# A change to a kernel

A Trainium2 kernel in raw Bass. Each change is traced through the code before it is run; then its result is given, and at the end why.

## The inputs

From the reference program:

~~~python
D_MODEL = 1024
BATCH = 1
SEQ = 256
DEPTH = 2
NSA_HEADS = 8
NSA_GROUPS = 2
NSA_HPG = NSA_HEADS // NSA_GROUPS
NSA_DK = 64
NSA_DV = 64
CMP_BLOCK = 32
CMP_STRIDE = 16
SLC_BLOCK = 64
N_SELECT = 16
WINDOW = 512
MLA_HEADS = 8
MLA_NOPE = 64
MLA_ROPE = 32
MLA_V = 64
MLA_Q_RANK = 384
MLA_KV_RANK = 256
ROPE_THETA = 10000.0
D_FF = 2816
N_MOD = 9
Q_BLOCK = 128
NORM_EPS = 1e-6
IN_SPLITS = (
    NSA_HEADS * NSA_DK,
    NSA_GROUPS * NSA_DK,
    NSA_GROUPS * NSA_DV,
    NSA_GROUPS * NSA_DK,
    NSA_GROUPS * NSA_DV,
    NSA_GROUPS * NSA_DK,
    NSA_GROUPS * NSA_DV,
    3 * NSA_HEADS,
    MLA_Q_RANK,
    MLA_KV_RANK,
    MLA_ROPE,
    2 * D_MODEL,
)
IN_TOTAL = sum(IN_SPLITS)
N_MIXERS = 2
N_A_LAYERS = (DEPTH + 1) // 2
N_B_LAYERS = DEPTH // 2
RMS_EPS = 1e-6
LRU_WIDTH = D_MODEL
LRU_HEADS = 4
LRU_BLOCK = LRU_WIDTH // LRU_HEADS
CONV_WIDTH = 4
LRU_C = 8.0
RWKV_HEAD = 64
RWKV_HEADS = D_MODEL // RWKV_HEAD
DECAY_LORA = 64
AAA_LORA = 64
GATE_LORA = 128
def setup_inputs(seed=0):
    out = dict(first_inputs(seed))
    for name, value in second_inputs(seed + 1).items():
        if name != "x":
            out[name + "_2"] = value
    return out
def setup_inputs(seed=0):
    import zlib
    import numpy as np
    out = dict(_drawn_inputs(seed))
    spreads = {}
    factors = {'cmpk_pe': 3.374,
     'mla_q_norm': 8.0,
     'mla_kv_norm': 5.332,
     'a_conv_b_2': 2.81,
     'a_gate_b_2': 8.0,
     'b_w1_2': 8.0,
     'b_w2_2': 8.0,
     'b_a0_2': 2.907,
     'b_a1_2': 2.999,
     'b_a2_2': 3.08,
     'b_gn_b_2': 33.685,
     'a_b_in_2': 3.126,
     'b_gn_g_2': 2.667}
    for name, (base, spread) in spreads.items():
        noise = np.random.default_rng([zlib.crc32(name.encode()), seed]).standard_normal(out[name].shape)
        drawn = base * np.exp(spread * noise) if base else spread * noise
        out[name] = __import__('jax').numpy.asarray(drawn.astype(out[name].dtype))
    for name, factor in factors.items():
        out[name] = (out[name] * factor).astype(out[name].dtype)
    return out
~~~

## The kernel

This version passes the check below. Parts that the changes do not touch are left out, as marked.

~~~python
import numpy as np
import concourse.bass as bass
from concourse import mybir
from contextlib import ExitStack
F32 = mybir.dt.float32
F32R = mybir.dt.float32r
ALU = mybir.AluOpType
ACT = mybir.ActivationFunctionType
AX = mybir.AxisListType
P = 128
D = 1024
S = 256
KD = D // P
QT = S // P
DEPTH = 2
# ... lines 16 to 19 left out
GROUPS = 2
HPG = HEADS // GROUPS
# ... lines 22 to 26 left out
QH = NOPE + ROPE
# ... lines 28 to 45 left out
HEAP = 112 * 256
TILES = 8
CW = TILES * P
# ... lines 49 to 65 left out
    turn = np.zeros((P, S))
# ... lines 67 to 110 left out
class Halves:
# ... lines 112 to 114 left out
        return self.both[:, i]
# ... lines 116 to 122 stand in the diff
          "kk_a": "kk", "key_copied": "key_tok", "key_swapped": "key_tok", "exp_before": "exp_plus", "inv_t_copied": "y_inv"}
# ... lines 124 to 127 left out
def t_bank(n, q):
# ... lines 129 to 134 stand in the diff
    def __init__(self, nc, ctx, seen):
# ... lines 136 to 143 left out
    def did(self, name, key, also=(), by=1):
        kind = "bank_filled" if name.endswith("_raw") else SHARED.get(name, name)
        self.counts[kind] = self.counts.get(kind, 0) + by
        for event in ((name, key), *also):
            assert event not in self.events, event
            self.events[event] = (kind, self.counts[kind], self.taken)
        return self.sem(kind), by
    def of(self, name, key):
        if self.seen is None:
            return self.sem("first_writing"), 1
        sem, count, taken = self.seen[(name, key)]
        if (name, key) in self.events:
            taken = self.events[(name, key)][2]
        if not self.fixed:
            self.taken = max(self.taken, taken)
        return self.sem(sem), count
def program(nc, dram, out, seen, stream):
    ctx = ExitStack()
    with ctx:
        led = Ledger(nc, ctx, seen)
        did, of = led.did, led.of
        order = []
        kinds, split_no = [], {}
        def ahead(taken):
            free, taken = taken % 1 > 0, int(taken)
# ... lines 169 to 190 left out
        consts = sb("consts", [P, CONST_W])
# ... lines 192 to 197 stand in the diff
        nmax = sb("nmax", [P, 4, HPG])
# ... lines 199 to 205 left out
        heap = sb("heap", [P, HEAP])
        free = [0]
        def take(n):
            free[0] += n
            assert free[0] <= HEAP, free
            return heap[:, free[0] - n:free[0]]
# ... lines 212 to 226 left out
        latent_cols = take((KQ + KKV) * S)
        latent_n = latent_cols.rearrange("p (k t) -> p k t", t=S)
        cmp_prob_t = latent_cols[:, 0:GROUPS * HPG * P].rearrange("p (g j k q) -> p g j k q", g=GROUPS, j=HPG, k=1)
# ... lines 230 to 235 stand in the diff
        key_tok = take(QT * 2 * ROPE).rearrange("p (t c) -> p t c", t=QT)
        kcc = take(CMP_STRIDE)
# ... lines 238 to 243 stand in the diff
        gu = scores[:, :, :, :].rearrange("p a (b m) t -> p (a b) m t", m=2)
# ... lines 245 to 252 left out
        free[0] = 0
        slot = [tall() for _ in range(HEAP // (KD * S))]
        def slots(a, n, off=0):
            return heap[:, a * KD * S + off:a * KD * S + off + n]
        mem_n = slot[0]
        t_out, t_sq = slot[11], slot[12]
        UW = S + CONV - 1
        y_br = slot[1]
        u_pad = slots(2, KD * UW).rearrange("p (k t) -> p k t", t=UW)
        conv, rg, ig, decay, th, lru_b, lru_h = slot[4:11]
        conv_hl = halves("conv", 9 * KD * S)
# ... lines 264 to 270 stand in the diff
        up2 = slots(9, KD * S).rearrange("p (a m t) -> p a m t", m=2, t=S)
        def by_head(i, n=1):
            return slots(i, n * KD * S).rearrange("p (q h m t) -> p q h m t", q=QT, h=RH, m=n)
# ... lines 274 to 299 left out
        SUM_A, SUM_B, SUM_C, PART, SUM_X, ROOT, RSTD, RSTD_X, RX2, RX4 = range(10)
# ... lines 301 to 325 left out
        def vec(name, i=0, n=1):
            a = VEC_AT[name][0]
            return vecs[:, a + i:a + i + n]
# ... lines 329 to 335 left out
        def cols(b, w=S, at=0):
            return bank[:, b, at:at + w]
        ident, ones, eps = const("ident"), const("ones"), const("eps")
        UNITS, PV = [], []
# ... lines 340 to 368 left out
        ADA_FIRST = [seg * KD + k for k in range(KD) for seg in (1, 0)]
        slot_of = {}
        held = {}
        block = ctx.enter_context(nc.Block())
# ... lines 373 to 380 stand in the diff
                sp.dma_start(ring[:, n % RING, 0:w], dram[name][i][:, 0:w]).then_inc(
                    led.sem(f"weights_in_{n % RING}"), 16)
            for j in range(KD // 2):
                sp.wait_ge(*of("x_added", ((DEPTH - 1, 5), 2 * j + 1)))
                sp.dma_start(out[:, 2 * j:2 * j + 2, :], X[:, 2 * j:2 * j + 2, :]).then_inc(
                    *did("out_stored", j, by=16))
            sp.wait_ge(*of("out_stored", KD // 2 - 1))
        @block.tensor
        def _(pe):
            led.taken, led.fixed = 0, True
            readers = {}
            def refill(*banks):
                for b in banks:
                    for event in readers.pop(b, ()):
                        pe.wait_ge(*of(*event))
# ... lines 396 to 415 left out
            def arrived(name, i, w=CW):
                n = take_chunk(name, i, w, "whole")
                pe.wait_ge(led.sem(f"weights_in_{n % RING}"), 16 * (n // RING + 1))
                return ring[:, n % RING, 0:w], ("weights_used", n)
            def mm(o, w, r, first, last):
                return nc.tensor.matmul(o, w, r, start=first, stop=last)
            def hold(b, n):
                refill(b)
                for _ in range(n):
                    mm(cols(b, P), ident, ident, True, True)
            turn = [0]
            def next_bank(n=4):
                turn[0] += 1
                b = (turn[0] - 1) % n
                refill(b)
                return b
            def ada_take(chunks):
                for i in chunks:
                    slot_of[i] = take_chunk("w_ada", i, CW, "ada")
# ... lines 435 to 439 left out
            def squares_sum(n, k, kn, tts=range(QT)):
                if k == 0:
                    refill(4, 5)
                pe.wait_ge(*of("squares", (n, k)))
                src = sq if isinstance(n, int) else t_sq
                for t in tts:
                    mn = mm(bank[:, 4 + t, 0:1], src[:, k, t * P:(t + 1) * P], ones[:, 0:1],
                            k == 0, k == kn - 1)
# ... lines 448 to 472 stand in the diff
                        f = (KD - 1) * part
                        if n in JOINED:
                            hold(7, 2)
                        if part:
                            pe.wait_ge(*of(SUM_DONE[what], (n, f)))
                        else:
                            pe.wait_ge(*of("sum_added", (n, what, KD - 2)))
# ... lines 480 to 482 left out
                mn.then_inc(*did("square_sums", n))
                readers[4] = readers[5] = [("mix_sums", n)]
            def spread_two(n, n2):
                for m, which, b in ((n, RSTD, 6), (n2, RSTD_X, 7)):
# ... lines 487 to 492 stand in the diff
                        pe.wait_ge(*of("rroot", m))
                        for t in range(QT):
                            mn = mm(cols(b, P, t * P), mix_stat[:, which, t:t + 1].broadcast_to((P, P)), ident,
                                    True, True)
                        all_used()
                        mn.then_inc(*did("rstd", m))
                        readers[b] = [("rstd_read", m)]
# ... lines 500 to 505 stand in the diff
                w, *used = cut(name, i)
                b = next_bank() if b is None else b
                for k in range(KD):
                    mn = mm3(cols(b), w, k, [part[:, k, :] for part in x], k == 0, k == KD - 1)
                mn.then_inc(*did(*done, also=used))
                readers[b] = readers_of
                held[done] = b
            def project_wide(name, i, x, done, readers_of, b):
# ... lines 514 to 517 left out
                mn.then_inc(*did(*done, also=used))
                readers[b] = readers_of
            def project_wide_first(items, x, ready, after=()):
# ... lines 521 to 526 stand in the diff
                    for w, *used, done, readers_of, b in took:
                        mn = mm_wide(b, w, k, x, k, k == 0, k == KD - 1)
                        if k == KD - 1:
                            mn.then_inc(*did(*done, also=used))
# ... lines 531 to 546 left out
            def down(name, i0, x, kt, hidden, s, norm, reader="residual", ffn=None):
# ... lines 548 to 550 left out
                for f in range(KD):
                    ada_step(ffn, KF + f)
                    b = next_bank()
                    for k in range(kt):
# ... lines 555 to 569 left out
                        elif ends:
                            mn.then_inc(*did("chunk_used", (s, m), also=ends))
                    readers[b] = [(reader, (s, f))]
                    held["down_raw", (s, f)] = b
                if isinstance(norm, int) and norm < 6:
                    squares_of_two(norm)
                else:
                    if norm == (1, 1):
# ... lines 578 to 591 stand in the diff
# ... lines 592 to 601 left out
            def mix(l, s, norm, next_norm):
# ... lines 603 to 841 left out
                for c in range(4):
                    for name, x, first in (("w_a", oa_hl, 0), ("w_b", ob_hl, 2)):
# ... lines 844 to 848 left out
                        for e in range(2):
# ... lines 850 to 854 left out
                            mn.then_inc(*did(name + "_raw", (l, f), also=used if e else []))
# ... lines 856 to 876 stand in the diff
                            f = 2 * h + e
                            if f % 4 == 0:
                                w, *used = cut("a_gate_w", (g * KD + f) // 4)
# ... lines 880 to 896 left out
            def mem_key(i, f, b, k0, k1):
# ... lines 898 to 900 left out
                w, used = key_chunk[0]
                for k in range(k0, k1):
                    if (i, f) == (0, 0):
                        pe.wait_ge(*of("normed2", ("mem", k)))
                    mn = mm(cols(b), w[:, k * P:(k + 1) * P], mem_n[:, k, :], k == 0, k == KD - 1)
                if k1 == KD:
# ... lines 907 to 928 stand in the diff
# ... lines 929 to 931 left out
                for q in range(QT):
                    refill(4 + 2 * q, 5 + 2 * q)
                    for h in range(MH):
                        for k in range(2):
                            pe.wait_ge(*of("mem_q", (i, 2 * h + k)))
                            mn = mm(bank[:, 4 + 2 * q + h // 2, (h % 2) * S:(h % 2 + 1) * S],
                                    q2[:, 2 * h + k, q * P:(q + 1) * P], k2[:, 2 * h + k, :],
# ... lines 939 to 945 stand in the diff
                    for h in range(MH):
                        for k in range(QT):
                            c = (h % 2) * S + k * P
                            mn = nc.tensor.transpose(bank[:, 4 + 2 * q + h // 2, c:c + P],
                                                     sc2[:, q, h, k * P:(k + 1) * P], ident)
# ... lines 951 to 958 stand in the diff
                    pe.wait_ge(*of("mem_prob_t_b", (i, q)))
# ... lines 960 to 966 stand in the diff
                hold(7, 9)
# ... lines 968 to 1277 left out
        def _(dve):
# ... lines 1279 to 1281 left out
            def work_ahead(upto):
                led.fixed = True
                for n in range(worked[0], upto):
                    worked[0] = n + 1
                    if kinds[n] == "cut":
                        j = split_no[n]
                        dve.wait_ge(*of("weight_upper", j))
                        V.tensor_tensor(w_lo[:, n % RING, :], ring[:, n % RING, :],
                                        w_hi[:, j % SPLITS, :].bitcast(F32), ALU.subtract).then_inc(
                            *did("weight_lower", j))
# ... lines 1292 to 1298 stand in the diff
                        w = ring[:, n % RING, :]
                        V.tensor_tensor_reduce(w, w, c_rows[:, :], half, vec("b_ada", i), ALU.mult, ALU.add,
                                               mod[:, i:i + 1]).then_inc(
                            *did("ada_mod", i, also=[("weights_used", n)]))
                led.fixed = False
            def due(name, key):
                event = of(name, key)
                if not starting[0]:
                    work_ahead(ahead(int(led.taken)))
                return event
            def modulated(*chunks):
                for i in chunks:
                    work_ahead(slot_of[i] + 1)
                    dve.wait_ge(*of("ada_mod", i))
# ... lines 1313 to 1323 left out
            def rstd(n, w=QT):
                dve.wait_ge(*due("root", n))
                V.reciprocal(root[:, 2, 0:w], root[:, 1, 0:w]).then_inc(*did("rroot", n))
# ... lines 1327 to 1484 left out
            def step(ins, also=()):
                link[0] += 1
                ins.then_inc(*did("dve_chain", link[0], also=also))
                dve.wait_ge(*due("dve_chain", link[0]))
# ... lines 1489 to 1495 stand in the diff
            V.tensor_scalar(lam[:, 0, :], lam[:, 0, :], 0.0, None, ALU.max)
            V.tensor_tensor(lam[:, 3, :], vec("final_norm", 0, KD), vec("ln", 0, KD), ALU.mult).then_inc(
# ... lines 1498 to 1516 left out
                    V.scalar_tensor_tensor(mem_n[:, k, :], mem_n[:, k, :], vec("mem_norm", k), cols(4), ALU.mult,
                                           ALU.mult).then_inc(
                        *did("normed2", ("mem", k), also=[("rstd_read", "mem")] if k == KD - 1 else []))
# ... lines 1520 to 1617 left out
            def recurrent(i):
# ... lines 1619 to 1628 left out
                for k in range(KD):
# ... lines 1630 to 1635 left out
                    for tap in range(1, CONV):
                        step(V.scalar_tensor_tensor(conv[:, k, :], u_pad[:, k, tap:tap + S],
                                                    vec("conv_w", tap * KD + k), conv[:, k, :],
                                                    ALU.mult, ALU.add),
# ... lines 1640 to 1647 stand in the diff
                    V.tensor_tensor(ig[:, k, :], ig[:, k, :], conv[:, k, :], ALU.mult).then_inc(
                        *did("i_conv", k))
                for k in range(KD):
                    dve.wait_ge(*due("lru_tanh", k))
# ... lines 1652 to 1821 left out
                    V.tensor_tensor(of_heads(lak, n), ps[:, 1, 0], mask("before"), ALU.mult).then_inc(
                        *did("mats_part", (n, 0)))
# ... lines 1824 to 1916 left out
        def _(act):
# ... lines 1918 to 1920 left out
            def work_ahead(upto):
                led.fixed = True
                for n in range(worked[0], upto):
                    worked[0] = n + 1
                    if kinds[n] == "cut":
                        j = split_no[n]
                        act.wait_ge(led.sem(f"weights_in_{n % RING}"), 16 * (n // RING + 1))
                        if j >= SPLITS:
                            act.wait_ge(*of("cut_used", j - SPLITS))
                        A.activation(w_hi[:, j % SPLITS, :], ring[:, n % RING, :], ACT.Copy).then_inc(
                            *did("weight_upper", j))
                led.fixed = False
            def due(name, key):
                event = of(name, key)
                if not starting[0]:
                    work_ahead(ahead(led.taken))
                return event
# ... lines 1938 to 1945 left out
            def squares(n, ready):
# ... lines 1947 to 1952 left out
            def root_of(n, counts=(D,)):
                act.wait_ge(*due("square_sums", n))
                for c, cnt in enumerate(counts):
                    A.activation(root[:, 1, 2 * c:2 * c + 2], bank[:, 4:6, c], ACT.Sqrt, scale=1.0 / cnt, bias=eps
                                 ).then_inc(*did("root_part", (n, c), also=[("root", n)] * (c == len(counts) - 1)))
            def mix_root(n, what, ready):
# ... lines 1959 to 1966 stand in the diff
                    A.activation(xn[:, k, :], xn[:, k, :], ACT.Identity, bias=sh(k)).then_inc(
# ... lines 1968 to 1974 stand in the diff
                            act.wait_ge(*due("hidden_lower", (s, f - 4)))
                        b = pair_bank(2 * f)
                        A.activation(gu[:, f % 4], bank[:, b:b + 2, S:2 * S], ACT.Copy).then_inc(
                            *did("gate_up_half", (s, f)))
                    if s == 0 and f == 8:
                        act.dma_start(attn_consts, dram["attn_consts"]).then_inc(
                            *did("attn_consts_in", 0, by=16))
                        act.dma_start(w2[:, :, :], dram["w2"]).then_inc(*did("w2_in", 0, by=16))
# ... lines 1983 to 1986 left out
                    if f >= 2:
# ... lines 1988 to 1993 stand in the diff
                    A.activation(wk[:, i, :], cols(held["in_raw", (l, i)]), ACT.Square).then_inc(*did("squares", (("m", l), i)))
                for i in range(2, 4):
                    act.wait_ge(*due("in_raw", (l, 5 + i)))
                    A.activation(kv_t[:, i, :], cols(held["in_raw", (l, 5 + i)]), ACT.Copy).then_inc(*did("kv_attn", (l, i)))
                root_of(("m", l), (QRANK, KVRANK))
                for i in range(HPG):
                    act.wait_ge(*due("in_raw", (l, 9 + i)))
                    A.activation(q_t[:, i, :], cols(held["in_raw", (l, 9 + i)]), ACT.Copy, scale=DK ** -0.5).then_inc(
# ... lines 2002 to 2055 left out
                def out_t(i):
                    q, us = PV[i]
# ... lines 2058 to 2092 left out
                for part in range(1, len(GATE_PARTS)):
# ... lines 2094 to 2110 stand in the diff
                    shift(n, lambda k: mods(l, 3 * s3, k))
# ... lines 2112 to 2140 left out
            def recurrent(i):
                for f in LRU_ORDER:
                    if f >= KD:
                        evac("lru_in_raw", f, u_pad[:, f - KD, CONV - 1:], "lru_in", ACT.Identity,
                             bias=vec("b_in", f))
                        k = f - KD - 1
                        if k >= 0:
                            upper(conv_hl, k, conv[:, k, :], ("conv", k), ("conv_upper", k))
# ... lines 2149 to 2155 stand in the diff
                             bias=vec("gate_b", g * KD + f))
                act.wait_ge(*due("lam", 0))
                act.wait_ge(*due("lru_gate", (0, KD - 1)))
                for k in range(KD):
                    A.activation(decay[:, k, :], rg[:, k, :], ACT.Exp, scale=lam[:, 3, k:k + 1]).then_inc(
# ... lines 2161 to 2166 stand in the diff
                    A.activation(lru_b[:, k, :], lru_b[:, k, :], ACT.Sqrt).then_inc(*did("lru_mult", k))
# ... lines 2168 to 2172 left out
                mixed((i, 0), (i, 1), ln(i, 1), lambda f: vec("b_out", f))
            def keys(i, fs=range(KD)):
# ... lines 2175 to 2180 stand in the diff
                act.wait_ge(*due("rstd_x", (i, 2)))
                for q in range(QT):
                    act.wait_ge(*due("mem_neg_max", (i, q)))
                    for h in range(MH):
                        A.activation(sc2[:, q, h, :],
# ... lines 2186 to 2196 stand in the diff
                                 bank[:, 4 + 2 * q, :].rearrange("p (j k q) -> p j k q", j=2, k=2),
                                 ACT.Copy).then_inc(*did("mem_prob_t_a", (i, q)))
                for q in range(QT):
                    act.wait_ge(*due("mem_out_raw", (i, q)))
                    A.activation(o2_hl[0][:, :, q * P:(q + 1) * P],
                                 bank[:, 2 * q:2 * q + 2, :].rearrange("p b (f q) -> p (b f) q", f=4),
                                 ACT.Copy).then_inc(*did("mem_out_upper", (i, q)))
# ... lines 2204 to 2220 left out
            def delta_mixer(i):
                act.dma_start(delta_consts[:, :], dram["delta_consts"]).then_inc(
                    *did("delta_consts_in", 0, by=16))
                def part(j, k):
                    A.activation(xs_t[j][:, k, :], xn[:, k, :], ACT.Identity,
                                 scale=vecs[:, mu_rest + {3: 1, 4: 4, 5: 5}[j] * KD + k:][:, 0:1]).then_inc(
# ... lines 2227 to 2291 left out
            def delta_core():
# ... lines 2293 to 2311 left out
                for q in range(QT):
                    act.wait_ge(*due("pu_raw", q))
                    A.activation(head_units(q, 0), solved_banks(q, 0), ACT.Copy).then_inc(*did("pu_front", q))
                for cs, bs in (((0, 1), (0, 1)), ((2, 3), (6, 7))):
                    act.wait_ge(*due("own_raw", cs))
                    for c, b in zip(cs, bs):
                        A.activation(xn[:, :, c * CH:(c + 1) * CH],
# ... lines 2319 to 2325 stand in the diff
                due("rstd", n)
            def entered_upper(n, n2, gain):
                for k in range(KD):
# ... lines 2329 to 2331 left out
                    A.activation(xn_hl[0][:, k, :], X[:, k, :], ACT.Identity, scale=gain(k)).then_inc(
                        *did("normed_upper", (n2, k)))
                due("rstd", n)
# ... lines 2335 to 2343 stand in the diff
                else:
# ... lines 2345 to 2354 left out
        def _(pool):
# ... lines 2356 to 2363 left out
            def sums(n):
                for f in range(1, KD - 1):
                    for what in sums_of(n):
                        pool.wait_ge(*of(SUM_DONE[what], (n, f)))
                        if f > 1:
                            pool.wait_ge(*of("sum_added", (n, what, f - 1)))
                        acc = sum_tile(n, what, 0)
                        G.tensor_tensor(acc, acc, sum_tile(n, what, f), ALU.add).then_inc(
                            *did("sum_added", (n, what, f)))
            def added(n):
                for k in range(n[1] != 5, KD):
# ... lines 2375 to 2380 stand in the diff
                if l == 0:
                    pool.wait_ge(*of("attn_consts_in", 0))
                pool.wait_ge(*of("rope_key", l))
                G.tensor_tensor(rope_k[rr, :], rope_k[rr, :], const("turn")[rr, :], ALU.mult).then_inc(
# ... lines 2385 to 2390 left out
                    G.tensor_tensor(x, x, bcast_mid(const("turn")[rr, :], 2), ALU.mult).then_inc(
                        *did("turned", (l, p2)))
# ... lines 2393 to 2398 left out
                    G.tensor_tensor(s_, s_, bcast(den[:, u % 4, :], w), ALU.mult).then_inc(*did("probs", (l, u)))
# ... lines 2400 to 2406 stand in the diff
                        pool.wait_ge(*of("normed2", ((i, 0), k)))
                        G.tensor_tensor(xx[:, k, 1:S], xn[:, k, 0:S - 1], xn[:, k, 1:S], ALU.subtract).then_inc(
                            *did("xx_rest", k))
                    for k in range(KD):
                        pool.wait_ge(*of("rkv", (1, k)))
                        G.tensor_tensor(kk_t[:, k, :], k_t[:, k, :], vec("k_k", k).broadcast_to((P, S)), ALU.mult).then_inc(
# ... lines 2413 to 2453 left out
def tiles(w):
    k, f = w.shape
    t = w.reshape(k // P, P, f // P, P).transpose(2, 0, 1, 3)
    return np.ascontiguousarray(t.reshape(-1, TILES, P, P).transpose(0, 2, 1, 3)).reshape(-1, P, CW)
def columns(v):
    return v.reshape(-1, P).T
def laid_out(x):
    a = {k: np.asarray(v) for k, v in x.items()}
    L = range(DEPTH)
# ... lines 2463 to 2481 left out
    each = lambda f: np.concatenate([f(l) for l in L])
# ... lines 2483 to 2515 left out
    d["lora2"] = np.stack([np.pad(v, ((0, P - v.shape[0]), (0, 0))) for v in lora])
# ... lines 2517 to 2524 stand in the diff
    for target in (*scrap, nc):
        dram = {k: target.dram_tensor(k + "_dram", s, F32, kind="ExternalInput").ap()
# ... lines 2527 to 2539 left out
~~~

## The check

Each version is built for the chip and then run in the instruction-level simulator with its race detector on. The run must end, and the outputs must be finite and agree with the reference within bounds. A version can fail by a data race, a semaphore race, a deadlock, NaN or inf, wrong values, a read of memory that it has not written, or a refusal by the build. The simulator fills memory that was never written with NaN and refuses most reads of bytes that still belong to an earlier tile.

## Change 1, to the kernel above

~~~diff
--- before.py
+++ after.py
@@ -116,7 +116,8 @@
     def __iter__(self):
         return iter((self.both[:, 0], self.both[:, 1]))
 FILLED = ("square_sums", "rstd", "head_sums", "head_spread", "chunk_used")
-SHARED = {"root_part": "root", **{n: "bank_filled" for n in FILLED},
+SHARED = {"root_part": "root", "mem_root": "root", "mem_gained": "lru_tanh", "mem_rstd": "rden",
+          "mem_kept": "x_in", "mem_back": "x_in", "mem_v_in": "mem_in", **{n: "bank_filled" for n in FILLED},
           **{n: "half_copied" for n in ("gate_up_half", "up2_half", "mixed_half")},
           **{n: "halves_added" for n in ("gate_up", "up2", "mixed")},
           "xs_part": "xs_upper", "mu_rest": "gain_product", "k_gain": "lora_out", "k_mixed": "kk",
@@ -129,6 +130,11 @@
     return turn_of(n) ^ (4 if q else 2)
 def i_bank(n, q):
     return turn_of(n) ^ (4 * (n == LEVELS - 1) + 2 * q)
+VALUE_BANKS = [0, 1, 2, 3, 6, 7, 3, 6]
+EARLY_VALUES = [(0, f) for f in range(KD - 1)] + [(1, f) for f in range(KD - 1)]
+AT_START = len(VALUE_BANKS)
+def value_at(n):
+    return EARLY_VALUES[AT_START + n - 1]
 def inv_t_done(n, q):
     return ("inv_t" if q else "inv_t_copied"), (n, q)
 class Ledger:
@@ -192,6 +198,8 @@
         vecs = sb("vecs", [P, VEC_W])
         mod = sb("mod", [P, DEPTH * NMOD * KD])
         c_rows = sb("c_rows", [P, D])
+        mem_store = nc.dram_tensor("mem_store", (P, KD, S), F32, kind="Internal").ap()
+        value_store = nc.dram_tensor("value_store", (DEPTH, P, KD, QT, P), F32, kind="Internal").ap()
         silu = sb("silu", [P, 2, S])
         root = sb("root", [P, 4, 4])
         mix_stat = sb("mix_stat", [P, 10, QT])
@@ -230,6 +238,7 @@
         v_mla = tall(QT, HEADS * DK)
         oa_hl = parts("branch_a", free[0], free[0] + HPG * S, n=HPG)
         take(2 * HPG * S)
+        branch_b_at = free[0]
         ob_hl = parts("branch_b", free[0], free[0] + HPG * S, n=HPG)
         take(2 * HPG * S)
         cmp_h = take(2 * CMP_STRIDE).rearrange("p (v n) -> p v n", v=2)
@@ -238,6 +247,8 @@
         vcc = take(P)[0:CMP_STRIDE, :]
         rope_k = take(S)
         attn_consts = take(ATTN_W)
+        mem_g = heap[:, branch_b_at:branch_b_at + KD * S].rearrange("p (k t) -> p k t", t=S)
+        value_stage = take(2 * S).rearrange("p (u c) -> p u c", u=2)
         bank = ctx.enter_context(nc.psum_tensor("banks", [P, 8, 512], F32))
         hid = arena.rearrange("p (k t) -> p k t", t=S)
         hid_hl = halves("hidden", 0, KF)
@@ -264,7 +275,7 @@
         lru_hl = halves("lru", 5 * KD * S)
         q2, k2 = slot[1], slot[13]
         o2_hl = halves("memory_read", 9 * KD * S)
-        v2 = slots(5, KD * S).rearrange("p (k c) -> p k c", k=QT)
+        v2 = slots(5, KD * S).rearrange("p (f t c) -> p f t c", f=KD, t=QT)
         sc2 = slots(2, KD * S).rearrange("p (u h k) -> p u h k", u=QT, h=MH)
         pt2 = slots(3, KD * S).rearrange("p (u h k q) -> p u h k q", u=QT, h=MH, k=QT)
         hid2_hl = halves("hidden2", KD * S, KF2)
@@ -373,8 +384,8 @@
         @block.sync
         def _(sp):
             led.taken = 0
+            sp.dma_start(vecs[:, :], dram["vecs"]).then_inc(*did("vecs_in", 0, by=16))
             sp.dma_start(c_rows[:, :], dram["c_rows"]).then_inc(*did("c_in", 0, by=16))
-            sp.dma_start(vecs[:, :], dram["vecs"]).then_inc(*did("vecs_in", 0, by=16))
             for n, (name, i, w) in enumerate(stream):
                 if n >= RING:
                     sp.wait_ge(*of("weights_used", n - RING))
@@ -448,25 +459,62 @@
                 if k == kn - 1:
                     mn.then_inc(*did("square_sums", n))
                     readers[4] = readers[5] = [("root", n)]
+            value_chunk = [None]
+            def mem_value(l, f, b, a, z, late=False):
+                for m in range(a, z):
+                    t, k = m // KD, m % KD
+                    if m == 0:
+                        refill(b)
+                        value_chunk[0] = arrived("c_w_v", l * KD + f)
+                    if m < KD:
+                        if (l, f) == EARLY_VALUES[0]:
+                            pe.wait_ge(*of("mem_gained", k))
+                        elif (l, f) in (value_at(2), value_at(5)) and m == 0:
+                            pe.wait_ge(*of("mem_back", l if (l, f) == value_at(5) else 0))
+                    w, used = value_chunk[0]
+                    src = mem_n if late else mem_g
+                    mn = mm(cols(b, P, t * P), src[:, k, t * P:(t + 1) * P], w[:, k * P:(k + 1) * P],
+                            k == 0, k == KD - 1)
+                if z == QT * KD:
+                    mn.then_inc(*did("mem_v_raw", (l, f), also=[used]))
+                    readers[b] = [("mem_v", (l, f))]
+                    held["mem_v_raw", (l, f)] = b
+            def early_value(u, a=0, z=QT * KD):
+                n = u + 1 - AT_START
+                mem_value(*EARLY_VALUES[u], VALUE_BANKS[u] if n < 1 else 3 if n == 6 else 7, a, z)
+            def gap_value(n, a, z):
+                early_value(AT_START + n - 1, a, z)
             def squares_of_two(n):
-                hold(7, 0 if n == "mem" else 3)
+                gap_value(n, 0, 4)
                 pe.wait_ge(*of("sum_added", (n, SUM_A, KD - 2)))
                 squares_sum(n, 0, KD)
                 squares_sum(n, KD - 1, KD)
             def all_used():
                 led.taken = len(order) + 0.5
             def spread(n):
-                hold(7, 4)
+                if n:
+                    gap_value(n, 4, 10)
                 refill(4)
                 pe.wait_ge(*of("rroot", n))
                 for t in range(QT):
                     mn = mm(cols(4, P, t * P), root[:, 2, t:t + 1].broadcast_to((P, P)), ident, True, True)
                 mn.then_inc(*did("rstd", n))
                 readers[4] = [("rstd_read", n)]
-                if n != "mem":
-                    hold(7, 8 if n else 60)
+                if n:
+                    gap_value(n, 10, 16)
+                    hold(6, 4)
+            def spread_mem():
+                refill(4)
+                pe.wait_ge(*of("mem_rstd", 0))
+                for t in range(QT):
+                    mn = mm(cols(4, P, t * P), root[:, 3, t:t + 1].broadcast_to((P, P)), ident, True, True)
+                mn.then_inc(*did("rstd", "mem"))
+                readers[4] = [("rstd_read", "mem")]
             def mix_sums(n, wait=0):
-                hold(7, wait)
+                if n == 6:
+                    gap_value(n, 0, 5)
+                else:
+                    hold(7, wait)
                 refill(4, 5)
                 for part in range(2):
                     for what in sums_of(n):
@@ -487,6 +535,8 @@
                     if m is not None:
                         if n == (1, 1):
                             mem_key(1, KD - 2, 7, 4, 7)
+                        elif n == 6:
+                            gap_value(n, *((5, 9) if m == n else (9, 13)))
                         else:
                             hold(7 if m == n else 5, 4)
                         refill(b)
@@ -500,6 +550,10 @@
                 if n == (1, 1):
                     mem_key(1, KD - 2, 7, 7, KD)
                     mem_keys(1, [KD - 1])
+                elif n == 6:
+                    gap_value(n, 13, 16)
+                    spread_mem()
+                    hold(5, 4)
                 else:
                     hold(5, 12 if n2 == (1, 0) else 10)
             def project(name, i, x, done, readers_of, b=None):
@@ -521,6 +575,7 @@
                 for *_, b in items:
                     refill(b)
                 took = [(*cut(name, i), done, readers_of, b) for name, i, done, readers_of, b in items]
+                held.setdefault("first_cuts", len(order))
                 ada_take(after)
                 for k in range(KD):
                     pe.wait_ge(*of(ready[0], (ready[1], k)))
@@ -578,14 +633,15 @@
                         mem_key(1, KD - 2, 7, 0, 4)
                     mix_sums(norm, 0 if norm == (1, 1) else 6)
             def ffn(s, l, which, norm, next_norm):
-                spread(norm)
+                if s:
+                    spread(norm)
                 def items(f):
                     return [(which + "_gate", l * KF + f, ("gate_raw", (s, f)), [("gate_up", (s, f))],
                              pair_bank(2 * f)),
                             (which + "_up", l * KF + f, ("up_raw", (s, f)), [("gate_up", (s, f))],
                              pair_bank(2 * f + 1))]
                 project_wide_first(items(0) + items(1)[0:1], xn_hl, ("normed_lower", norm),
-                                   ADA_FIRST[KD + 4:] if s == 0 else ())
+                                   ADA_FIRST[KD + 3:] if s == 0 else ())
                 if s == 0:
                     hold(7, 8)
                 else:
@@ -856,21 +912,43 @@
                             readers[b] = [(name + "_gated", (l, f))]
                             held[name + "_raw", (l, f)] = b
                 down("w_out", l * KD, xn_hl, KD, "merged_lower", s, next_norm)
+            early_value(0)
+            ada_take(ADA_FIRST[0:2])
+            early_value(1)
+            ada_take(ADA_FIRST[2:4])
             pe.wait_ge(*of("consts_in", 0))
             for k in range(KD):
                 squares_sum(0, k, KD)
-            ada_take(ADA_FIRST[:KD + 4])
+            early_value(2)
+            ada_take(ADA_FIRST[4:6])
+            spread(0)
+            early_value(3)
+            ada_take(ADA_FIRST[6:7])
+            refill(5)
+            pe.wait_ge(*of("sum_added", ("mem", SUM_A, KD - 2)))
+            pe.wait_ge(*of("squares", ("mem", KD - 1)))
+            for t in range(QT):
+                for k in (0, KD - 1):
+                    mn = mm(bank[:, 5, t:t + 1], t_sq[:, k, t * P:(t + 1) * P], ones[:, 0:1], k == 0, k == KD - 1)
+            mn.then_inc(*did("square_sums", "mem"))
+            readers[5] = [("root", "mem")]
+            early_value(4)
+            ada_take(ADA_FIRST[7:9])
+            early_value(5)
+            ada_take(ADA_FIRST[9:10])
+            early_value(6)
+            ada_take(ADA_FIRST[10:11])
+            early_value(7)
             for l in range(DEPTH):
                 ffn(3 * l, l, "ffn1", 3 * l, 3 * l + 1)
                 mix(l, 3 * l + 1, 3 * l + 1, 3 * l + 2)
                 ffn(3 * l + 2, l, "ffn2", 3 * l + 2, 3 * l + 3)
             spread_two(6, (0, 0))
             def recurrent(i):
+                turn[0] = 0
                 project_all([("a_w_in", f, ("lru_in_raw", f), [("lru_in", f)])
                              for f in LRU_ORDER],
                             xn_hl, ("normed_lower", (i, 0)))
-                squares_of_two("mem")
-                spread("mem")
                 for g in range(2):
                     for h in range(LRU_HEADS):
                         for e in range(2):
@@ -907,22 +985,6 @@
                     mn.then_inc(*did("mem_k_raw", (i, f), also=[used]))
                     readers[b] = [("mem_k", (i, f))]
                     held["mem_k_raw", (i, f)] = b
-            def mem_values(i):
-                for e in range(2):
-                    bs = [2 * e, 2 * e + 1]
-                    refill(*bs)
-                    for k in range(KD):
-                        if k % 2 == 0:
-                            w, used = arrived("c_w_v", (i * 2 + e) * KD // 2 + k // 2)
-                        for t in range(QT):
-                            mn = mm(cols(bs[t], 512), mem_n[:, k, t * P:(t + 1) * P],
-                                    w[:, k % 2 * 512:(k % 2 + 1) * 512], k == 0, k == KD - 1)
-                        if k == KD - 1:
-                            mn.then_inc(*did("mem_v_raw", (i, e), also=[used]))
-                        elif k % 2:
-                            mn.then_inc(*did("chunk_used", (i, "v", e, k), also=[used]))
-                    readers[bs[0]] = readers[bs[1]] = [("mem_v", (i, e))]
-                    held["mem_v_raw", (i, e)] = bs[0]
             def cross(i):
                 project_all([("c_w_q", i * KD + f, ("mem_q_raw", (i, f)), [("mem_q", (i, f))])
                              for f in range(KD)], xn_hl, ("normed_lower", (i, 2)))
@@ -939,7 +1001,7 @@
                                     k == 0, k == 1)
                     mn.then_inc(*did("mem_scores_raw", (i, q)))
                     readers[4 + 2 * q] = readers[5 + 2 * q] = [("mem_exps", (i, q))]
-                mem_values(i)
+                mem_value(i, KD - 1, next_bank(), 0, QT * KD, late=True)
                 for q in range(QT):
                     refill(4 + 2 * q, 5 + 2 * q)
                     pe.wait_ge(*of("mem_probs", (i, q)))
@@ -951,8 +1013,8 @@
                     mn.then_inc(*did("mem_prob_t_raw", (i, q)))
                     readers[4 + 2 * q] = [("mem_prob_t_a", (i, q))]
                     readers[5 + 2 * q] = [("mem_prob_t_b", (i, q))]
-                for e in range(2):
-                    pe.wait_ge(*of("mem_v", (i, e)))
+                pe.wait_ge(*of("mem_v", (i, KD - 1)))
+                pe.wait_ge(*of("mem_v_in", i))
                 for q in range(QT):
                     refill(2 * q, 2 * q + 1)
                     pe.wait_ge(*of("mem_prob_t_a", (i, q)))
@@ -960,7 +1022,7 @@
                     for f in range(KD):
                         for k in range(QT):
                             mn = mm(bank[:, 2 * q + f // 4, (f % 4) * P:(f % 4 + 1) * P],
-                                    v2[:, k, f * P:(f + 1) * P], pt2[:, q, f // 2, k, :],
+                                    v2[:, f, k, :], pt2[:, q, f // 2, k, :],
                                     k == 0, k == QT - 1)
                     mn.then_inc(*did("mem_out_raw", (i, q)))
                     readers[2 * q] = readers[2 * q + 1] = [("mem_out_lower", (i, q))]
@@ -1292,7 +1354,7 @@
                     elif kinds[n] == "ada":
                         i = order[n][1]
                         half = 0.5 if i // KD % NMOD in (2, 8) else 1.0
-                        if n == 0:
+                        if i == ADA_FIRST[0]:
                             dve.wait_ge(*of("c_act", 0))
                             dve.wait_ge(*of("bias_half", 0))
                         dve.wait_ge(led.sem(f"weights_in_{n % RING}"), 16 * (n // RING + 1))
@@ -1489,7 +1551,9 @@
             bias_steps()
             modulated(KD, 0, KD + 1, 1, KD + 2, 2)
             rstd(0)
-            modulated(KD + 3, 3)
+            modulated(KD + 3)
+            dve.wait_ge(*due("root", "mem"))
+            V.reciprocal(root[:, 3, 0:QT], root[:, 0, 0:QT]).then_inc(*did("mem_rstd", 0))
             lv = vec("lam", 0, KD)
             step(V.tensor_scalar(lam[:, 0, :], lv, -1.0, None, ALU.mult))
             step(V.tensor_tensor(lam[:, 1, :], lv, lam[:, 0, :], ALU.max), [("lam_abs", 0)])
@@ -1640,8 +1704,8 @@
                              [("conv", k)] if tap == CONV - 1 else [])
                     for done in [k - 1] * (k > 0) + [k] * (k == KD - 1):
                         lower(conv_hl, done, conv[:, done, :], ("conv_upper", done), ("conv_lower", done))
-                rstd("mem")
                 dve.wait_ge(*due("rstd", "mem"))
+                dve.wait_ge(*due("mem_in", 1))
                 mem_normed()
                 for k in range(KD):
                     dve.wait_ge(*due("lru_gate", (1, k)))
@@ -1959,8 +2023,36 @@
                 act.wait_ge(*due(ready, n))
                 A.activation(stat_of(ROOT), stat_of(what), ACT.Sqrt, scale=1.0 / D, bias=eps).then_inc(
                     *did("root_part", (n, 0), also=[("root", n)]))
+            def value_out(u):
+                l, f = EARLY_VALUES[u]
+                if u == 0:
+                    act.wait_ge(*due("mem_rstd", 0))
+                act.wait_ge(*due("mem_v_raw", (l, f)))
+                if u >= 2:
+                    act.wait_ge(*due(f"value_stored_{u % 2}", u - 2))
+                b = held["mem_v_raw", (l, f)]
+                for t in range(QT):
+                    ins = A.activation(value_stage[:, u % 2, t * P:(t + 1) * P], cols(b, P, t * P), ACT.Identity,
+                                       scale=root[:, 3, t:t + 1])
+                ins.then_inc(*did("mem_v", (l, f)))
+                act.wait_ge(*due("mem_v", (l, f)))
+                act.dma_start(value_store[l][:, f], value_stage[:, u % 2, :].rearrange("p (t c) -> p t c", t=QT)
+                              ).then_inc(*did(f"value_stored_{u % 2}", u, by=16))
+            def values_stored():
+                for u in range(len(EARLY_VALUES) - 2, len(EARLY_VALUES)):
+                    act.wait_ge(*due(f"value_stored_{u % 2}", u))
+            def values_in(i):
+                act.dma_start(v2[:, 0:KD - 1], value_store[i][:, 0:KD - 1]).then_inc(*did("mem_v_in", i, by=16))
             def shift(n, sh):
                 for k in range(KD):
+                    if n == 0 and k in (1, 4):
+                        value_out({1: 2, 4: 3}[k])
+                    if n == 0 and k == 5:
+                        value_out(4)
+                        work_ahead(held["first_cuts"])
+                        value_out(5)
+                    if n == 0 and k == 7:
+                        value_out(6)
                     if k == KD - 2:
                         starting[0] = False
                     act.wait_ge(*due("scaled", (n, k)))
@@ -1968,7 +2060,11 @@
                         *did("normed", (n, k)))
                     upper(xn_hl, k, xn[:, k, :], ("normed", (n, k)), ("normed_upper", (n, k)))
             def ffn(s):
+                value_out(AT_START + s - 1)
                 for f in range(KF + 2):
+                    if s == 0 and f == 4:
+                        act.wait_ge(*due("mem_gained", KD - 1))
+                        act.dma_start(mem_store, mem_g).then_inc(*did("mem_kept", 0, by=16))
                     if f < KF:
                         act.wait_ge(*due("up_raw", (s, f)))
                         if f >= 4:
@@ -1988,6 +2084,9 @@
                         upper(hid_hl, f - 2, gu[:, (f - 2) % 4, 0, :], ("hidden", (s, f - 2)),
                               ("hidden_upper", (s, f - 2)))
             def mix(l, s):
+                value_out(AT_START + s - 1)
+                if l == 0:
+                    act.wait_ge(*due("mem_kept", 0))
                 for i in range(KQ + KKV):
                     act.wait_ge(*due("in_raw", (l, i)))
                     A.activation(latent[:, i, :], cols(held["in_raw", (l, i)]), ACT.Copy).then_inc(*did("latent", (l, i)))
@@ -2094,17 +2193,32 @@
                     merge_gate(part)
                 for f in range(KD):
                     upper(xn_hl, f, xn[:, f, :], ("merged", (s, f)), ("merged_upper", (s, f)))
+                act.dma_start(mem_g, mem_store).then_inc(*did("mem_back", l, by=16))
+            act.dma_start(mem_n, dram["mem"]).then_inc(*did("mem_in", 0, by=16))
             act.dma_start(X[:, :, :], dram["x"]).then_inc(*did("x_in", 0, by=16))
             act.dma_start(consts[:, :], dram["consts"]).then_inc(*did("consts_in", 0, by=16))
+            act.wait_ge(*due("vecs_in", 0))
+            act.wait_ge(*due("mem_in", 0))
+            for k in range(KD):
+                A.activation(mem_g[:, k, :], mem_n[:, k, :], ACT.Identity, scale=vec("mem_norm", k)).then_inc(
+                    *did("mem_gained", k))
             act.wait_ge(*due("c_in", 0))
             A.activation(c_rows[:, :], c_rows[:, :], ACT.Silu).then_inc(*did("c_act", 0))
+            for k in range(KD):
+                A.activation(t_sq[:, k, :], mem_n[:, k, :], ACT.Square).then_inc(*did("squares", ("mem", k)))
             act.wait_ge(*due("x_in", 0))
             squares(0, None)
+            act.wait_ge(*due("consts_in", 0))
             root_of(0)
+            act.wait_ge(*due("square_sums", "mem"))
+            A.activation(root[:, 0, 0:QT], bank[:, 5, 0:QT], ACT.Sqrt, scale=1.0 / D, bias=eps).then_inc(
+                *did("mem_root", 0, also=[("root", "mem")]))
             act.wait_ge(*due("lam_abs", 0))
             A.activation(lam[:, 2, :], lam[:, 1, :], ACT.Exp, scale=-1.0).then_inc(*did("lam_exp", 0))
             act.wait_ge(*due("lam_exp", 0))
             A.activation(lam[:, 2, :], lam[:, 2, :], ACT.Ln, bias=1.0).then_inc(*did("lam_ln", 0))
+            value_out(0)
+            value_out(1)
             for l in range(DEPTH):
                 for s3 in range(3):
                     n = 3 * l + s3
@@ -2149,7 +2263,6 @@
                     else:
                         evac("lru_in_raw", f, y_br[:, f, :], "lru_in", ACT.Gelu_apprx_tanh, bias=vec("b_in", f))
                 upper(conv_hl, KD - 1, conv[:, KD - 1, :], ("conv", KD - 1), ("conv_upper", KD - 1))
-                root_of("mem")
                 for g, dst in ((0, rg), (1, ig)):
                     for f in range(KD):
                         evac("lru_gate_raw", (g, f), dst[:, f, :], "lru_gate", ACT.Sigmoid,
@@ -2161,6 +2274,7 @@
                         *did("lru_decay", k))
                     A.activation(th[:, k, :], rg[:, k, :], ACT.Tanh, scale=lam[:, 2, k:k + 1]).then_inc(
                         *did("lru_tanh", k))
+                values_stored()
                 keys(i, range(2))
                 for k in range(KD):
                     act.wait_ge(*due("lru_mult_sq", k))
@@ -2175,6 +2289,7 @@
                 for f in fs:
                     evac("mem_k_raw", (i, f), k2[:, f, :], "mem_k")
             def cross(i):
+                values_in(i)
                 for f in range(KD):
                     evac("mem_q_raw", (i, f), q2[:, f, :], "mem_q", scale=256 ** -0.5)
                 mix_root((i, 2), SUM_X, "mix_sums")
@@ -2186,11 +2301,9 @@
                                      bank[:, 4 + 2 * q + h // 2, (h % 2) * S:(h % 2 + 1) * S], ACT.Exp,
                                      scale=mix_stat[:, RSTD_X, q:q + 1], bias=nmax[:, q, h:h + 1], accum_out=den[:, q, h:h + 1]).then_inc(
                             *did("mem_exp", (i, q, h), also=[("mem_exps", (i, q))] if h == MH - 1 else []))
-                for e in range(2):
-                    act.wait_ge(*due("mem_v_raw", (i, e)))
-                    b = held["mem_v_raw", (i, e)]
-                    A.activation(v2[:, :, e * 512:(e + 1) * 512], bank[:, b:b + 2, :], ACT.Copy).then_inc(
-                        *did("mem_v", (i, e)))
+                act.wait_ge(*due("mem_v_raw", (i, KD - 1)))
+                A.activation(v2[:, KD - 1].rearrange("p t c -> p (t c)"), cols(held["mem_v_raw", (i, KD - 1)]),
+                             ACT.Copy).then_inc(*did("mem_v", (i, KD - 1)))
                 for q in range(QT):
                     act.wait_ge(*due("mem_prob_t_raw", (i, q)))
                     A.activation(pt2[:, q, 0:2, :, :],
@@ -2319,7 +2432,7 @@
                                      bank[:, b, :].rearrange("p (k t) -> p k t", t=CH), ACT.Copy).then_inc(
                             *did("own", c))
             two_roots(6, (0, 0))
-            act.dma_start(mem_n, dram["mem"]).then_inc(*did("mem_in", 0, by=16))
+            act.dma_start(mem_n, dram["mem"]).then_inc(*did("mem_in", 1, by=16))
             def normed_upper(n):
                 for k in range(KD):
                     upper(xn_hl, k, xn[:, k, :], ("normed2", (n, k)), ("normed_upper", (n, k)))
@@ -2335,9 +2448,7 @@
                 for k in range(KD):
                     A.activation(t_sq[:, k, :], X[:, k, :], ACT.Square).then_inc(*did("squares", (n2, k)))
             normed_upper((0, 0))
-            act.wait_ge(*due("mem_in", 0))
-            for k in range(KD):
-                A.activation(t_sq[:, k, :], mem_n[:, k, :], ACT.Square).then_inc(*did("squares", ("mem", k)))
+            value_out(AT_START + 5)
             for i in range(DEPTH):
                 if i == 0:
                     recurrent(i)
@@ -2375,6 +2486,7 @@
                     pool.wait_ge(*of("mixed_n", (n, k)))
                     G.tensor_tensor(X[:, k, :], X[:, k, :], t_out[:, k, :], ALU.add).then_inc(
                         *did("x_added", (n, k)))
+            sums("mem")
             for l in range(DEPTH):
                 ffn(3 * l)
                 sums(3 * l + 1)
@@ -2400,7 +2512,6 @@
                 sums(3 * l + 2)
                 ffn(3 * l + 2)
                 sums(3 * l + 3)
-            sums("mem")
             for i in range(DEPTH):
                 if i == 1:
                     for k in range(KD):
@@ -2517,8 +2628,7 @@
     for n in ("c_w_q", "c_w_o", "m_w_up", "m_w_down"):
         d[n] = each(lambda l: tiles(a[n + "_2"][l]))
     d["c_w_kv"] = each(lambda l: tiles(a["c_w_kv_2"][l][:, 0:D]))
-    d["c_w_v"] = a["c_w_kv_2"][:, :, D:].reshape(DEPTH, KD // 2, 2, P, 2, 512).transpose(
-        0, 4, 1, 3, 2, 5).reshape(-1, P, CW)
+    d["c_w_v"] = each(lambda l: tiles(a["c_w_kv_2"][l][:, D:]))
     return {k: np.ascontiguousarray(v) for k, v in d.items()}
 def build(scrap, nc, shapes):
     seen, stream = None, []
~~~

### Trace

1. Hunks in order.
- `SHARED`: new events on the semaphores of root, lru_tanh, rden, x_in and mem_in.
- Globals: `VALUE_BANKS`, `EARLY_VALUES` (14 pairs), `AT_START = 8`, `value_at`.
- DRAM scratch `mem_store`, `value_store`. Heap views `mem_g` (over `branch_b`) and `value_stage` (512 elements).
- `v2` becomes [f, t, c] in slot 5.
- sync: `vecs` is loaded before `c_rows`.
- PE: `mem_value`, `gap_value` in banks 7 and 3; `spread_mem` in bank 4; fewer holds; `first_cuts`; a new prologue; `mem_values` removed; cross reads the new layout.
- DVE: first-ada test, `mem_rstd`, waits before `mem_normed`.
- ACT: `value_out`, `values_stored`, `values_in`, the `mem_store` save and reload, a new prologue.
- Pool: `sums("mem")` moves first. Host: `c_w_v` becomes tiles.

2. Arithmetic of a value block. `tiles(w)` gives for each f a [128, 1024] chunk whose k-th 128 columns are rows of K tile k. `mem_value` reads `w[:, k * P:(k + 1) * P]` from chunk `l * KD + f`. The stationary operand is `mem_g[:, k, t*P:...]`, so the output is [token, 128 columns] at bank columns t*128. m runs 0..15: m=0 is t=0,k=0 with start; m=7 stops; m=8 starts t=1; m=15 stops. The second start clears the bank's bits, but the t=0 group is complete, so no partial sum is lost; the Trainium skill's PSUM page says bits, not data, are cleared. Consistent.

3. Scaling. `mem_g` is mem times the gain. `value_out` multiplies by `root[:, 3, t:t + 1]`, one reciprocal RMS per token partition. The kernel's order (gain, then rstd) gives the reference's product, since the rstd, one factor per token, commutes with the matmul. The late block f=7 reads the fully normed `mem_n` and copies without scale. `v2[:, f, k, :]` meets `pt2[:, q, f // 2, k, :]`, two f per head. All 8 f are filled: 0..6 by DMA, 7 by ACT, and PE waits for both `mem_v (i, 7)` and `mem_v_in i`.

4. Coverage of the 14 blocks. Prologue: u=0..7. `gap_value(n)` is u=7+n: n=1..5 through `squares_of_two` (0..4) and `spread` (4..10, 10..16); n=6 through `mix_sums` (0..5) and `spread_two` (5..9, 9..13, 13..16). ACT: u=0,1 before the loop, 2..6 in `shift(0)`, 7 in `ffn(0)`, 8 in `mix(0,1)`, 9 in `ffn(2)`, up to 12 in `ffn(5)`, 13 after `normed_upper((0, 0))`. Each u occurs once.

5. Banks. Does anything overwrite an unread block? u=6 uses bank 3 after u=3; `refill(b)` waits `mem_v` of u=3, read at shift k=4. u=7 uses bank 6 after u=4, read at k=5. Gap blocks sit in bank 7, and `hold(6, 4)` and the sums in 4 and 5 avoid it. For n=6 the two rstd spreads take 6 and 7, and the value is in 3, so the old `hold(7...)` had to go and did. `turn[0] = 0` makes bank 3 the fourth taken in the recurrent block, and `refill` waits `mem_v` u=13, which ACT issues before `recurrent`. The square sums of mem go to bank 5 after `refill(5)` on root 0.

6. Startup as a cycle question. ACT at k=5 calls `work_ahead(held["first_cuts"])`. Stream: v0,a0,a1,v1,a2,a3,v2,a4,a5,v3,a6,v4,a7,a8,v5,a9,v6,a10,v7 is 0..18; cuts are 19..21; ada 11..15 are 22..26. Shift k=5 needs ada 11 (n=22), which DVE reaches only after `weight_lower` of 19..21, which needs ACT's uppers: the added call provides exactly those. v6 and v7 wait on u=3 and u=4, both emitted before that call. v5 in bank 7 has no earlier reader. If `refill` for the first ffn banks waits on u=6 or u=7, ACT still finishes the shift, since its inputs come from DVE, the stream and PE's value blocks, and those blocks stand ahead of that `refill` in PE's order.

7. Ring depth. If a cut's ring slot is released only at k=7 by PE, then n=26 needs slot 26-RING already used, so RING of at least 8 is needed; before, cuts at 12..14 and last ada 18 needed 7. RING is in a left-out line, so this remains open; the shift from `KD + 4` to `KD + 3` raises the need by one.

8. mem_g lifetime. Its size is 8*256 = 2048, and the `branch_b` halves are 2*4*256 = 2048. Reads before mix 0: u=0..8, all evacuated by `value_out(8)` at the start of ACT's mix. ACT then waits `mem_kept`, so the save is complete before ACT overwrites the region. The reload issues after ACT waited every `merged`, which follows the branch-b matmuls. u=9 waits `mem_back 0`, u=12 waits `mem_back 1`; u=10 and u=11 follow on PE. Before mix 1, u=11 is evacuated by ACT. Closed for ACT; other writers of `branch_b` are left out.

9. value_stage. u=0 waits `mem_rstd`, so reads of `t_sq` for mem are past, should they share bytes. Reuse waits `value_stored` of u-2. The store DMA issues after ACT waits its own `mem_v`; both activations are in one FIFO. Before `keys` writes slot 13, `values_stored` waits u=12 and 13. Earlier ones were awaited in the chain, so `values_in(0)` reads finished DRAM data.

10. Shared DMA semaphores. x_in: 16, then `mem_kept` issued after ACT waited x_in; `mem_back 0` after `mem_kept`; `mem_back 1` after u=9's evacuation, which implies `mem_back 0`. mem_in: load 1 after load 0 was awaited; `mem_v_in 0` after the keys, which follow DVE's `mem_in 1` wait; `mem_v_in 1` after PE waited number 0. No two are in flight together. The value_stored pair has one semaphore per parity, each awaited before reuse.

11. values_in overwrites slot 5. In cross, ACT issues it after `mixed`, whose raw results follow PE's reads of the recurrent halves. Ordered for layer 0; delta's end is similar in the printed lines, its details left out.

12. `modulated(KD + 3)` drops chunk 3. ACT reads shift 3 after `scaled (0, 3)`; whether the scale loop itself calls `modulated` for k=3 is left out. Rows 0 and 3 of `root` have no other printed writer.

13. Operands. ACT reads PSUM and writes SBUF, DMA touches only SBUF and DRAM, the scale is a [P, 1] operand. `sums("mem")` on Pool needs only ACT's squares, issued early, so nothing behind it starves.

14. Weighing: no printed line gives a fault. The remaining doubts are ring depth (a hang) and chunk 3 (a race). The riskiest new access is the reload of `mem_g`, closed by the `mem_back` wait before u=9 and u=12. The forecast is a pass, with deadlock at startup the likeliest alternative.

Verdict before the run: it passes the check (chance of passing: 66 in 100).

### Result

The version passed the check. It also gave the right result on a Trainium2 chip.

## Why change 1 passed

A near version failed with a data race:

~~~text
RaceCondition: Single-core race (core 0)
WRITE(heap) without proper synchronization with prior op READ(heap) that updates value_stored_1 to 112, but this WRITE only waited on value_stored_1 >= 96. The prior op is SDMA packets on HWDGE queue of Activation (qActDynamicHW) engines 0,1,2,3,4,5,6,7,8,9,10,11,12,13,14,15 (#22 on engine 0).
Prior Instruction I-24620 : ACT DMACopy wait:S[mem_v]>=14 out=[dt.float32@value_store_set+263680:[[2048, 128], [1, 256]]] in=[dt.float32@heap_set+28112:[[28672, 128], [1, 256]]] queue=qActDynamicHW mode=Copy oob_is_err=True cce_op=AluOpType.bypass single_packet=False ant_dge_precooked=True  update:S[value_stored_1]+=16
[cut]
~~~

From that version to this one:

~~~diff
--- before.py
+++ after.py
@@ -2039,8 +2039,8 @@
                 act.dma_start(value_store[l][:, f], value_stage[:, u % 2, :].rearrange("p (t c) -> p t c", t=QT)
                               ).then_inc(*did(f"value_stored_{u % 2}", u, by=16))
+            def values_stored():
+                for u in range(len(EARLY_VALUES) - 2, len(EARLY_VALUES)):
+                    act.wait_ge(*due(f"value_stored_{u % 2}", u))
             def values_in(i):
-                us = [u for u, (l, f) in enumerate(EARLY_VALUES) if l == i]
-                for u in us[-2:]:
-                    act.wait_ge(*due(f"value_stored_{u % 2}", u))
                 act.dma_start(v2[:, 0:KD - 1], value_store[i][:, 0:KD - 1]).then_inc(*did("mem_v_in", i, by=16))
             def shift(n, sh):
@@ -2275,4 +2275,5 @@
                     A.activation(th[:, k, :], rg[:, k, :], ACT.Tanh, scale=lam[:, 2, k:k + 1]).then_inc(
                         *did("lru_tanh", k))
+                values_stored()
                 keys(i, range(2))
                 for k in range(KD):
~~~

The place that could most easily break is `value_stage`, the two-half staging area in the heap, because the block DMAs read it. ACT's wait on `mem_v` orders the copy before its DMA, but it does not show that the DMA has finished reading; `value_stored_{u % 2}` does.

The fourteen blocks give seven odd u (1, 3, 5, 7, 9, 11, 13), so the last odd store, u=13, brings `value_stored_1` to 112. `value_out` for u=13 itself waits only for u=11, which is 96.

The near version waited for the last two stores of layer i inside `values_in`. For i=0 those are u=5 and u=6, and `values_in(0)` comes only in `cross`, after the `mem_k` copies, so u=13 stayed open at those copies. The message shows a heap WRITE that had waited only for 96, while the store read from element 28112.

Slot 13 (`k2`) spans 26624 to 28671, so the writer is likely a `mem_k` copy into `k2`; the message does not name it. The passing version calls `values_stored()` just before `keys(i, range(2))`. It waits for u=12 and u=13 on ACT's queue, ahead of those copies.

The rule comes from the message and the skill's DMA page: only the full semaphore count shows that a DMA is done. The passing version also ran right on the chip; the near one's chip run is not shown.

The trace in hindsight. Step 9 decided it: it tied `values_stored` to the key writes in slot 13 and to u=12 and 13. Step 14 ranked the `mem_g` reload as riskiest, but the near failure lay in `value_stage`.

One false step, 5: "so the old hold(7...) had to go and did". The n=6 value sits in bank 3, and `hold` refills bank 7 before writing it; the printed lines show no need for its removal, only useful work put in its place.

Steps 7 and 12 rested on left-out lines (RING, the scale loop), and steps 5 and 11 partly so (`project_all`, delta's end). Step 4's use of `spread` for n=1 and 4 needs the unprinted body of `mix`. The pass settles the doubts over ring depth and chunk 3 for this build.

To carry over. When a change stages data for DMA stores in heap bytes that a later phase reuses, check that the final store of each semaphore is awaited before the first reuse, not just before the stored data is read back.
